# A change to a kernel

A Trainium2 kernel in raw Bass. Each change is traced through the code before it is run; then its result is given, and at the end why.

## The inputs

From the reference program:

~~~python
D_MODEL = 2048
BATCH = 1
SEQ = 256
DEPTH = 1
GRID_W = 64
CTX_LEN = 256
EPS = 1e-6
RWKV_HEADS = 16
RWKV_HEAD = 64
RWKV_DIM = RWKV_HEADS * RWKV_HEAD
DECAY_LORA = 96
AAA_LORA = 96
GATE_LORA = 256
N_DIR = 2
DECAY_SCALE = math.exp(-0.5)
LNX_EPS = 64e-5
MLA_HEADS = 16
Q_LORA = 512
KV_LORA = 512
QK_NOPE = 128
QK_ROPE = 64
V_HEAD = 128
ROPE_THETA = 10000.0
ATTN_SCALE = (QK_NOPE + QK_ROPE) ** -0.5
Q_BLOCK = 128
D_FF = 5632
CONV_W = 3
N_BRANCH = 2
RWKV_IN = 3 * RWKV_DIM + N_DIR * DECAY_LORA + N_DIR * AAA_LORA + GATE_LORA
MLA_IN = Q_LORA + KV_LORA + QK_ROPE
GATE_IN = N_BRANCH * D_MODEL
D_IN = RWKV_IN + MLA_IN + GATE_IN
RWKV_SPLITS = [RWKV_DIM, 2 * RWKV_DIM, 3 * RWKV_DIM,
               3 * RWKV_DIM + N_DIR * DECAY_LORA,
               3 * RWKV_DIM + N_DIR * (DECAY_LORA + AAA_LORA)]
DEPTH_2 = 2
D_POOL = D_MODEL // 2
D_ATTN = D_MODEL // 2
D_MIX = D_POOL + D_ATTN
POOL_WINDOWS = (2, 4, 8, 16)
N_POOL_GROUPS = len(POOL_WINDOWS)
O_POOL_V = 0
def setup_inputs(seed=0):
    out = dict(first_inputs(seed))
    for name, value in second_inputs(seed + 1).items():
        if name != "x":
            out[name + "_2"] = value
    return out
def setup_inputs(seed=0):
    import zlib
    import numpy as np
    out = dict(_drawn_inputs(seed))
    spreads = {}
    factors = {'norm_mix_pre': 4.66,
     'norm_mix_post': 8.0,
     'norm_ffn_pre': 6.715,
     'norm_ffn_post': 8.0,
     'rwkv_k_k': 46.211,
     'rwkv_k_a': 6.018,
     'rwkv_lnx_w': 38.494,
     'rwkv_lnx_b': 37.079,
     'mla_q_norm': 8.0,
     'mla_kv_norm': 8.0,
     'gate_b': 8.0,
     'ffn_conv_b': 8.0,
     'norm_w_2': 4.159,
     'pool_scale_2': 6.495,
     'q_norm_w_2': 8.0,
     'k_norm_w_2': 8.0,
     'lambda_q1_2': 3.711,
     'lambda_k1_2': 23.709,
     'lambda_k2_2': 7.969,
     'subln_w_2': 42.324}
    for name, (base, spread) in spreads.items():
        noise = np.random.default_rng([zlib.crc32(name.encode()), seed]).standard_normal(out[name].shape)
        drawn = base * np.exp(spread * noise) if base else spread * noise
        out[name] = __import__('jax').numpy.asarray(drawn.astype(out[name].dtype))
    for name, factor in factors.items():
        out[name] = (out[name] * factor).astype(out[name].dtype)
    return out
~~~

## The kernel

This version passes the check below. Parts that the changes do not touch are left out, as marked.

~~~python
from contextlib import ExitStack
import numpy as np
import concourse.bass as bass
from concourse import mybir
F32 = mybir.dt.float32
F32R = mybir.dt.float32r
ACT = mybir.ActivationFunctionType
ALU = mybir.AluOpType
AX = mybir.AxisListType
P = 128
D = 2048
DC = D // P
TOK = 256
T2 = 2 * TOK
N = 512
EPS = 1e-6
RW = 1024
LORA = 96
MLA0 = 3 * RW + 4 * LORA + 256
GATE0 = MLA0 + 512 + 512 + 64
ATTN_SCALE = (128 + 64) ** -0.5
DECAY_SCALE = float(np.exp(-0.5))
LNX_EPS = 64e-5
CH = 64
FF = 5632
DIFF_SCALE = 64 ** -0.5
LAM_INIT = [0.8 - 0.6 * float(np.exp(-0.3 * l)) for l in range(2)]
POOL_WINDOWS = (2, 4, 8, 16)
# ... lines 29 to 35 stand in the diff
PHASES = [("ckv", 1, 16, 4, 3), ("kpe", 1, 16, 1, 0), ("cq", 1, 16, 4, 3), ("mla", 8, 8, 7, 7),
          ("kv", 4, 16, 4, 3), ("r", 2, 16, 4, 3), ("lora", 1, 16, 4, 3), ("gl", 1, 16, 2, 1),
          ("rwkv", 8, 0, 0, 0), ("gate", 8, 16, 4, 3), ("rproj", 4, 8, 4, 3), ("mproj", 4, 16, 4, 3),
          ("wout", 4, 16, 4, 3), ("ffn0", 1, 32, 8, 6), ("ffn", 10, 48, 8, 18), ("ffn1", 1, 16, 0, 12)]
for _l in range(2):
    PHASES += [(f"poolv{_l}", 2, 16, 4, 3), (f"qkva{_l}", 1, 48, 12, 9), (f"poolg{_l}", 2, 16, 4, 3),
               (f"qkvb{_l}", 1, 48, 12, 9), (f"attng{_l}", 2, 16, 4, 3), (f"out{_l}", 4, 16, 4, 3)]
def _bases():
    chunk, block, done = {}, {}, {}
    c = b = d = 0
    for name, n, nc_, nb, nd in PHASES:
        chunk[name], block[name], done[name] = c, b, d
        c, b, d = c + n * nc_, b + n * nb, d + n * nd
# ... lines 49 to 61 stand in the diff
RED_FFN = [(RED_LATE - RED_MID) * (i + 1) // 10 - (RED_LATE - RED_MID) * i // 10 for i in range(10)]
VEC = [("b_ada", 96), ("mix_pre", 16), ("mix_post", 16), ("ffn_pre", 16), ("ffn_post", 16), ("gate_b", 32),
       ("conv_w0", 44), ("conv_w1", 44), ("conv_w2", 44), ("conv_b", 44), ("q_norm", 4), ("kv_norm", 4),
       ("mu", 30), ("b_ada_2", 96), ("norm_2", 32), ("pool_scale", 16), ("qn_2", 2), ("kn_2", 2),
       ("subln", 2), ("lambda", 8)]
VOFF, _o = {}, 0
for _n, _w in VEC:
    VOFF[_n] = _o
    _o += _w
VCOLS = _o
CONST = [("ident", 128), ("ones", 128), ("bones", 128), ("bmean", 128), ("eps", 2), ("one", 1),
         ("rot", 128), ("cos", 256), ("sin", 256), ("masks", 18 * 64), ("restart", 512), ("eye64", 64),
         ("invcnt", 1024), ("hsel", 2)]
COFF, _o = {}, 0
for _n, _w in CONST:
    COFF[_n] = _o
    _o += _w
CCOLS = _o
# ... lines 80 to 129 left out
def head_constants():
    c = np.zeros((P, HCOLS), np.float32)
    half, row = np.arange(P) // 64, np.arange(P) % 32
    for i, n in enumerate("qk"):
# ... lines 134 to 138 left out
def at(labels, label, it=0, base=0):
    return base + it * len(labels) + labels.index(label) + 1
def red_tile(n):
    if n < RED_OWN:
        return n
    return RED_OWN + (n - RED_OWN) // 2 if n < RED_BOTH else RED_OWN + (RED_BOTH - RED_OWN) // 2 + n - RED_BOTH
def red_first(m):
    return next(n for n in range(RED_ALL) if red_tile(n) == m)
class Own:
    def __init__(self, eng, sem):
        self.eng, self.sem, self.n = eng, sem, 0
    def then(self, ins):
        ins.then_inc(self.sem, 1)
        self.n += 1
        self.eng.wait_ge(self.sem, self.n)
def build(nc, A, out):
    ctx = ExitStack()
    with ctx:
        def sem(name):
            return ctx.enter_context(nc.semaphore(name))
        SBUF0 = 16512
        def sb(name, shape, kb, dt=F32):
            return nc.alloc_sbuf_tensor_at(name, shape, dt, offset=SBUF0 + int(kb * 1024))
        psum = ctx.enter_context(nc.psum_tensor("psum", [P, 8, 512], F32))
        PS = [psum[:, i, :] for i in range(8)]
# ... lines 164 to 170 stand in the diff
        ada_sb = sb("ada_sb", [P, 256], 40)
        sc = sb("sc", [P, DC, 32], 43)
        con = sb("con", [P, CCOLS], 45)
        vec = sb("vec", [P, VCOLS], 64.75)
        mod1 = sb("mod1", [P, 96, 2], 67)
        mod2 = sb("mod2", [P, 96, 2], 67.75)
        gain = sb("gain", [P, DC, 2], 68.5)
        cT = sb("cT", [P, 2, DC, 2], 68.75)
        mu_keep = sb("mu_keep", [P, 30], 69)
        mu_half = sb("mu_half", [P, 30], 69.125)
        lam = sb("lam", [P, 6], 69.25)
        smx = sb("smx", [P, 16], 69.375)
        spare = sb("spare", [P, 1], 69.625)
        D0 = 70
        hhi = sb("hhi", [P, 2, DC, TOK], D0 + 0, F32R)
        hlo = sb("hlo", [P, 2, DC, TOK], D0 + 32, F32R)
        xT = sb("xT", [P, DC, T2], D0 + 96)
# ... lines 188 to 218 left out
        cond_l = sb("cond_l", [P, 2, D], D0 + 121.75)
# ... lines 220 to 301 left out
        v2 = sb("v2", [P, 4, N], D0 + 112)
        pr = sb("pr", [P, 3, 2, T2], D0 + 120)
        red_a = [sb(f"red_a{i}", [P, HALF], D0 + 112 + 4 * i) for i in range(2)]
# ... lines 305 to 307 left out
        cond_c = sb("cond_c", [P, D], D0 + 88)
        junk_1 = sb("junk_1", [P, HALF], 60.5)
# ... lines 310 to 341 left out
        ada_in = [sem(f"ada_in{i}") for i in range(ADA_RAW)]
        ada_hin = [sem(f"ada_hin{i}") for i in range(8)]
        ada_used = sem("ada_used")
# ... lines 345 to 350 left out
        red_done = sem("red_done")
# ... lines 352 to 355 left out
        cond_in3 = sem("cond_in3")
# ... lines 357 to 409 left out
        s_lo = sem("s_lo")
# ... lines 411 to 444 left out
        def units_at(l, k, step):
            return [u for u, first in enumerate(STARTS[l]) if first + LAG[l][step] == k]
# ... lines 447 to 480 left out
        cond_keep = nc.dram_tensor("cond_keep", (P, 2, D), F32, kind="Internal").ap()
# ... lines 482 to 484 left out
        def _(sp):
# ... lines 486 to 494 left out
            def cols(w, col, n=N, r0=0):
# ... lines 496 to 499 left out
            def ada_group(g):
                col = (g + 4) % ADA_HEAD * N
                for kh in range(8):
                    n = 8 * g + kh
                    if n >= 8:
                        sp.wait_ge(ada_used, n - 7)
                    sp.dma_start(ada_head[:, kh, :, :], A["w_ada"][256 * kh:256 * kh + 256, col:col + N].rearrange("(a p) n -> p a n", p=P)).then_inc(ada_hin[kh], 16)
            for g in range(4):
                ada_group(g)
            for r0, r1, g in ((0, 2, 4), (2, 4, 5), (4, 6, 6), (6, 8, 7)):
                seg(cols(w_in, MLA0 + 512, N, r0), C0["ckv"], 2 * r0, 2 * (r1 - r0))
# ... lines 511 to 514 left out
            with sp.Fori(0, 8) as it:
                cu, cq_ = sp.snap(it * N), sp.snap(it * 384)
                seg(cols(A["w_ukv"], cu), C0["mla"] + it * 8, 0, 4)
                seg(cols(A["w_uq"], cq_, 384), C0["mla"] + it * 8, 4, 4)
            with sp.Fori(0, 4) as it:
                col = sp.snap(it * N + RW)
                seg(cols(w_in, col), C0["kv"] + it * 16, 0, 16)
            with sp.Fori(0, 2) as it:
                col = sp.snap(it * N)
# ... lines 524 to 526 left out
            with sp.Fori(0, 8) as it:
                col = sp.snap(it * N + GATE0)
                seg(cols(w_in, col), C0["gate"] + it * 16, 0, 16)
            for name, w in (("rproj", "w_rwkv_proj"), ("mproj", "w_mla_proj"), ("wout", "w_out")):
                n = 8 if name == "rproj" else 16
                with sp.Fori(0, 4) as it:
                    col = sp.snap(it * N)
                    seg(cols(A[w], col), C0[name] + it * n, 0, n)
            def down(row0, row1, c0, lc0):
                for n in range(4):
                    seg(lambda r: A["w_down"][bass.ds((row0, row1)[r], 256), n * N:n * N + N].rearrange("(a p) n -> p a n", p=P),
# ... lines 538 to 540 left out
            with sp.Fori(0, 10) as it:
                c = C0["ffn"] + it * 48
                col, r0, r1 = sp.snap(it * N + N), sp.snap(it * N), sp.snap(it * N + 256)
# ... lines 544 to 546 left out
            down(10 * N, 10 * N + 256, C0["ffn1"], 0)
            for l in range(2):
                w = A["w_in_2"][l]
                def pairs(name, col0):
                    with sp.Fori(0, 2) as it:
                        col = sp.snap(it * N + col0)
                        seg(cols(w, col), C0[f"{name}{l}"] + it * 16, 0, 16)
                def heads(it):
                    for i, col in enumerate((2048, 3072, 4096)):
                        seg(cols(w, it * N + col), C0[f"qkv{'ab'[it]}{l}"], 16 * i, 16)
# ... lines 557 to 561 left out
                with sp.Fori(0, 4) as it:
                    col = sp.snap(it * N)
                    seg(cols(A["w_out_2"][l], col), C0[f"out{l}"] + it * 16, 0, 16)
            for k0, k1 in ((0, 4), (4, 8), (8, 12), (12, 13), (13, 14), (14, 15), (15, 16)):
                sp.wait_ge(blk_free, B0["out1"] + k1)
                sp.dma_start(out[:, k0:k1, :], xall[:, k0:k1, TOK:T2]).then_inc(out_st, 16)
            sp.wait_ge(out_st, 7 * 16)
        @block.gpsimd
        def _(pool):
            for i in range(4):
                pool.dma_start(xT[:, 4 * i:4 * i + 4, :], A["xT"][:, 4 * i:4 * i + 4, :]).then_inc(xT_in[i], 16)
            def reduce_own(m0, m1):
                for m in range(m0, min(m1, RED_OWN)):
                    if m >= 3:
                        pool.wait_ge(red_done, m - 2)
                    pool.dma_start(red_own[m % 3][:, :], A["w_adaT"][m // 2 * P:m // 2 * P + P, m % 2 * HALF:m % 2 * HALF + HALF]).then_inc(own_in[m % 3], 16)
            def reduce_in(n0, n1, bufs=red_raw):
                for m in range(red_tile(n0 - 1) + 1, red_tile(n1 - 1) + 1):
                    pool.wait_ge(red_done, red_first(max(m - 1, RED_OWN)))
                    pool.dma_start(bufs[m % 2][:, :], A["w_adaT"][m // 2 * P:m // 2 * P + P, m % 2 * HALF:m % 2 * HALF + HALF]).then_inc(red_in[m % 2], 16)
# ... lines 582 to 588 stand in the diff
            pool.wait_ge(mla_dve, 8 * len(MLA_DVE))
            pool.dma_start(o_keep, oT[:, :, :]).then_inc(o_saved, 16)
            pool.dma_start(cond_e[:, 0:2, :], A["cond"][:, 0:2, :]).then_inc(cond_in, 16)
            pool.sem_inc(sh_free, 1)
            reduce_own(0, 2)
            n_red = 2
            pool.wait_ge(o_saved, 16)
            pool.dma_start(cond_e[:, 2, :], A["cond"][:, 2, :]).then_inc(cond_in, 16)
            base = 0
            for p_, n in enumerate((RED_KV, RED_KV, RED_KV, RED_R, RED_R, RED_LORA)):
                for m in range(4):
                    if p_:
                        reduce_own(n_red, base + (2 * m + 1) * n // 16 + 3)
                        n_red = base + (2 * m + 1) * n // 16 + 3
                    pool.wait_ge(sh_done, p_ * 4 + m + 2)
                    if p_ < 4:
# ... lines 605 to 610 stand in the diff
                if p_ == 0:
                    pool.wait_ge(cond_ready, 3)
                    pool.dma_start(cond_keep, cond_e[:, 1:3, :]).then_inc(cond_st, 16)
                base += n
                last = base + 3
                reduce_own(n_red, last)
                n_red = last
            pool.wait_ge(cond_st, 16)
            pool.wait_ge(sh_done, 29)
            def keys_in(k0, r0):
                pool.dma_start(k_t[:, :], rkv[bass.ds(k0, 1), :, :].rearrange("o p t -> p (o t)")).then_inc(rw_in, 16)
                pool.dma_start(pv[:, 0:7], A["pvec"][bass.ds(r0, 1), :, :].rearrange("o p t -> p (o t)")).then_inc(rw_in, 16)
            def lora_in(f0):
                pool.dma_start(lw2[0:LORA, 0:2, :], A["w2"][:, :, bass.ds(f0, P)]).then_inc(rw_in, 16)
                pool.dma_start(lw2[0:LORA, 2:4, :], A["a2"][:, :, bass.ds(f0, P)]).then_inc(rw_in, 16)
            def receptance_in(r0):
                pool.dma_start(r_t[:, :], rkv[bass.ds(r0, 1), :, TOK:T2].rearrange("o p t -> p (o t)")).then_inc(rw_in, 16)
# ... lines 628 to 633 left out
            pool.wait_ge(red_done, RED_EARLY)
            for c in range(ADA_RAW):
                ada_half("w_ada", ADA_HEAD * N, 0, 0, c)
            def pair(it, snap, last):
                f0, r0, v1 = snap(it * P), snap(it), snap(it + 17)
                f1, r1, k1 = snap(it * P + P), snap(it + 1), snap(it + 9)
                col, next_ = snap(it * N + ADA_HEAD * N), snap(it * N + ADA_HEAD * N + N)
# ... lines 641 to 651 left out
                for kh in range(ADA_RAW, 8):
                    ada_half("w_ada", col, it, 0, kh)
                if not last:
                    for kh in range(ADA_RAW):
                        ada_half("w_ada", next_, it + 1, 0, kh)
            with pool.Fori(0, 7) as it:
                pair(it, pool.snap, False)
            pair(7, int, True)
            pool.wait_ge(rw_dve, len(FIRST_DVE) + 8 * len(RW_DVE))
            pool.dma_start(pv2[:, :], A["pvec2"][8, :, :]).then_inc(rw_in2, 16)
            pool.wait_ge(rw_in, 9 * 5 * 16)
            pool.wait_ge(v_in, 8 * 16)
            pool.wait_ge(rw_in2, 8 * 2 * 16 + 16)
            pool.wait_ge(rw_dve, RW_END)
            pool.wait_ge(s_lo, 4)
            pool.dma_start(cond_l[:, :, :], cond_keep).then_inc(cond_in2, 16)
            pool.wait_ge(ada_used, 8 * (ADA_HEAD + 8 * ADA_PAIR))
            pool.wait_ge(w_used, C0["gate"] + 8)
# ... lines 670 to 681 stand in the diff
            pool.dma_start(hcon[:, :], A["hconsts"]).then_inc(hcon_in, 16)
            pool.wait_ge(hcon_in, 16)
            pool.wait_ge(crow_in, 16)
            for l in range(2):
                if l == 0:
                    pool.wait_ge(x1_done, 2 * DC)
                else:
                    pool.wait_ge(blk_free, B0["poolv1"])
                pool.dma_start(x2_keep[:, :, l * TOK:T2], xall[:, :, l * TOK:T2]).then_inc(x2_saved, 16)
                pool.wait_ge(x2_saved, 16 * l + 16)
                pool.wait_ge(n_lo, (3 + l) * DC + 8)
                pool.dma_start(pw[:, :, :, :], A["pool_w"][l].rearrange("g (k p) n -> p g k n", p=P)).then_inc(pw_in, 16)
                pool.wait_ge(pw_in, 16 * l + 16)
                if l == 0:
                    pool.dma_start(cond_a[:, :, :], cond_keep).then_inc(cond_in3, 16)
                    reduce_in(RED_LATE, RED_TURN, red_a)
                    pool.wait_ge(cond_in3, 16)
                    pool.wait_ge(at_dve[0], len(AT_DVE[0]))
                    pool.wait_ge(red_done, RED_TURN)
# ... lines 701 to 714 stand in the diff
                        pool.dma_start(xall[:, 8 * i:8 * i + 8, TOK:T2], x2_keep[:, 8 * i:8 * i + 8, TOK:T2]).then_inc(x2_in, 16)
                        pool.wait_ge(x2_in, 32 + 16 * i)
        @block.tensor
        def _(pe):
            def ada_mm(kh, src):
                for kk in range(2):
                    for nh in range(2):
                        t = 32 * (2 * kk + nh)
                        mm = pe.matmul(PS[4][t:t + 32, 0:256], sc[:, 2 * kh + kk, :], src[:, kk, nh * 256:nh * 256 + 256],
                                       start=(kh == 0), stop=(kh == 7), tile_position=(0, t))
# ... lines 725 to 731 stand in the diff
            def ada_final(g):
                pe.wait_ge(ada_out, g + 1)
                for m in range(2):
                    mm = pe.transpose(PS[4][:, 256 + m * P:256 + m * P + P], ada_sb[:, m * P:m * P + P], ident)
                mm.then_inc(ada_fin, 1)
            def seg(c0, lc0, nch, b0, nblk, product, each=True, ready=None, between=None, parts=None, back=0):
                for k in range(nch):
                    slot = (lc0 + k) % HL
                    pe.wait_ge(w_lo, c0 + lc0 + k + 1)
                    if ready is not None:
                        pe.wait_ge(n_lo, ready + k + 1)
                    if parts and k % parts[1] == 0:
                        pe.wait_ge(s_lo, parts[0] + k // parts[1] + 1)
                    for m in range(nblk):
                        if k == 0 and callable(each):
                            each(m)
                        elif k == 0 and each:
                            pe.wait_ge(blk_free, b0 + m - 3 - back)
                        pairs, dst, first = product(m, k, slot)
                        for i, (l, r) in enumerate(pairs):
# ... lines 752 to 801 left out
            pe.wait_ge(mod_ready, ADA_HEAD)
# ... lines 803 to 933 left out
            for it in range(8):
# ... lines 935 to 944 left out
                def from_keys(d):
# ... lines 946 to 948 left out
                    for b in range(2):
                        for i, l in enumerate((b_s[d], k_s[d])):
# ... lines 951 to 960 left out
                def level_b(d, l):
                    if l > 1:
                        act_at(f"X{d}{l - 1}")
                    elif d == 1:
# ... lines 965 to 1119 left out
                for i in range(1, 7):
# ... lines 1121 to 1129 left out
                    if i == 6:
                        ada_final(it + ADA_HEAD)
# ... lines 1132 to 1328 left out
        def _(act):
            own = Own(act, act_own)
            def hi(c0, lcs, width=N):
# ... lines 1332 to 1338 left out
            def ada_take(g):
                act.wait_ge(ada_used, g * 8 + 8)
# ... lines 1341 to 1360 left out
            def shifted_split(T, buf, shift, dst, after, width=N, then=None):
                for k in range(DC):
# ... lines 1363 to 1378 left out
                    if k >= 2:
                        hi(after, [LA + k - 2], width if LA + k - 2 >= 16 else N)
# ... lines 1381 to 1435 left out
            for it in range(8):
# ... lines 1437 to 1451 left out
                for m, dst in enumerate((k_sb[it % 2][:, 0, :], k_sb[it % 2][:, 1, :], v_sb[it % 2][:, 0:2, :], v_sb[it % 2][:, 2:4, :])):
# ... lines 1453 to 1467 left out
                for m, dst in enumerate((qn[it % 2][:, 0, :], qn[it % 2][:, 1, :], qraw[:, :])):
# ... lines 1469 to 1480 left out
            for it in range(4):
# ... lines 1482 to 1494 left out
                elif it == 1:
# ... lines 1496 to 1565 left out
            for it in range(8):
# ... lines 1567 to 1635 left out
                ada_take(it + ADA_HEAD)
# ... lines 1637 to 1642 left out
            for half, dst in enumerate((g_rwkv, g_mla)):
# ... lines 1644 to 1678 left out
            for it in range(4):
                c = C0["wout"] + it * 16
                if it == 0:
# ... lines 1682 to 1685 left out
                    act.wait_ge(s_lo, 4 + 8 + 4)
# ... lines 1687 to 1760 left out
            def out_square(q):
# ... lines 1762 to 1764 left out
                elif q >= 2:
                    act.wait_ge(n_add, A0[X3] + max(1, q - 2))
                act.activation(nsq6[:, q % 2, :], xall[:, q, :], ACT.Square).then_inc(n_sq, 1)
            for l in range(2):
# ... lines 1769 to 1791 left out
                def heads(it):
# ... lines 1793 to 1798 left out
                                act.wait_ge(at_pe[l], at(AT_PE[l], f"n{n - 4}", it))
                            done(act.activation(sq2[:, n % 4, ts], qk[:, n, ts], ACT.Square))
                    for i in range(3):
                        if i < 2:
                            hi(c, range(16 * i + LA, 16 * i + 16 + LA))
                            if it == 0 and i == 0:
                                act.wait_ge(pw_mm, 4 * l + 4)
                        else:
                            if l:
                                act.wait_ge(at_dve[l], at(AT_DVE[l], "z", it))
                            elif it:
                                act.wait_ge(red_done, RED_BOTH)
                            squares(range(4))
                            hi(c, range(32 + LA, 41))
                            squares((4, 5))
                            hi(c, range(41, 45))
                            squares((6, 7))
                            hi(c, range(45, 48))
# ... lines 1817 to 1824 stand in the diff
                            dst = qk[:, 4 * i + m, ts] if i < 2 else v2[:, m, :]
                            act.activation(dst, PS[m][:, 0:dst.shape[1]], ACT.Copy).then_inc(blk_free, 1)
                        if l == 0 and it == 0 and i == 0:
                            act.wait_ge(lam_mm, 1)
                            act.activation(lam[:, 0:4], PS[7][:, 256:260], ACT.Exp).then_inc(lam_e, 1)
                def turned(it, k):
                    for u in units_at(l, k, 3):
                        if last_of(l, u):
                            h = units[u][0]
                            act.wait_ge(at_pe[l], at(AT_PE[l], f"PV{u}", it))
                            act.activation(mix[:, it * 4 + 8 + h, t0:T2], PS[7][:, t0:T2], ACT.Copy)
                            done(act.activation(qk[:, h, t0:T2], PS[7][:, t0:T2], ACT.Square))
                    for u in units_at(l, k, 2):
                        nk = 2 if units[u][1] < 2 else 4
                        act.wait_ge(at_pe[l], at(AT_PE[l], f"T{u}", it))
                        done(act.activation(aTs[:, u % 2, 0:nk, :], PS[6][:, 0:nk * P].rearrange("p (k q) -> p k q", q=P), ACT.Copy))
                def attention(it, k):
                    for u in units_at(l, k, 0):
# ... lines 1843 to 1884 left out
                if l == 0:
                    act.wait_ge(s_lo, 24)
# ... lines 1887 to 1899 left out
        def _(dve):
            own = Own(dve, dve_own)
            def lo(c0, lcs, width=N):
# ... lines 1903 to 1906 left out
            def reduced(n, cond, junk, raw_=red_raw):
                m = red_tile(n)
                j, b, half = n - red_first(m), m // 2 - RED_OWN // 2, slice(m % 2 * HALF, m % 2 * HALF + HALF)
                mod, b, bias = (mod2, b, V("b_ada_2", b)) if b >= 0 else (mod1, 96 + b, V("b_ada", 96 + b))
                if n < RED_OWN:
                    dve.wait_ge(own_in[m % 3], 16 * (m // 3) + 16)
                else:
                    dve.wait_ge(red_in[m % 2], 16 * ((m - RED_OWN) // 2) + 16)
                before = max(n - len(junk) + 1, red_first(m - 1) + j + 1 if m % 2 else 0)
                if before > 0:
                    dve.wait_ge(red_done, before)
                acc = mod[:, b, j:j + 1]
                dve.tensor_tensor_reduce(junk[n % len(junk)], (red_own[m % 3] if n < RED_OWN else raw_[m % 2])[:, :], cond[j][:, half], 1.0,
                                         acc if m % 2 else bias, ALU.mult, ALU.add, acc).then_inc(red_done, 1)
            both_of = lambda buf: [buf[:, 0, :], buf[:, 1, :]]
# ... lines 1922 to 1945 left out
            def modulated(T, src, buf, rs, hi_of, lo_of, after, width=N, first=None):
# ... lines 1947 to 2080 left out
            def lo_reduced(c, conds, junk, n, skip=0, width=N, after=N, shifts=None):
                for i in range(skip, 16):
# ... lines 2083 to 2085 left out
                    for _ in range((i - skip + 1) * n // (16 - skip) - (i - skip) * n // (16 - skip)):
                        reduced(lo_reduced.n, conds, both_of(junk))
                        lo_reduced.n += 1
            lo_reduced.n = 0
            for it in range(4):
# ... lines 2091 to 2109 left out
                if it:
                    lo_reduced(c, [cond_e[:, 0, :]], junk_e, RED_KV, 4 if it == 1 else 0, shifts=(lambda m: kv_shift(it - 1, m)) if it > 1 else None)
            for it in range(2):
                lo_reduced(C0["r"] + it * 16, [cond_e[:, 0, :]], junk_e, RED_R, shifts=lambda m: r_shift(0, m) if it else kv_shift(3, m))
            lo_reduced(C0["lora"], [cond_e[:, 0, :]], junk_e, RED_LORA, after=256, shifts=lambda m: r_shift(1, m))
            c = C0["gl"]
            for i in range(16):
                lo(c, (LA + i,), N if LA + i >= 16 else 256)
# ... lines 2118 to 2122 left out
            assert lo_reduced.n == RED_EARLY
# ... lines 2124 to 2183 left out
            def inverse_step(then, d, i):
                if i == 0:
                    then(TT(hb(aT[d]), two(2 * d, 256), mask4(M_STRICT + 1 - d), ALU.mult))
                elif i == 1:
                    then(TT(hb(xinv[d]), two(2 * d, 0), mask4(M_FIRST + d), ALU.mult))
                elif i == 2:
                    then(TT(aT[d][:, :, :], aT[d][:, :, :], eye8, ALU.add))
                elif i == 3:
# ... lines 2192 to 2219 left out
            for it in range(8):
# ... lines 2221 to 2258 left out
                def ada(j):
                    ada_bias(it + ADA_HEAD + j, mod1, "b_ada", it * 4 + 4 * ADA_HEAD + 4 * j)
# ... lines 2261 to 2307 left out
            def split_lo(src, hi_, lo_, g, n=4):
# ... lines 2309 to 2311 left out
                TT(lo_[:, s, :], src[:, s, :], hi_[:, s, :].bitcast(F32), ALU.subtract).then_inc(s_lo, 1)
            def block_done(c_end, d0, m, nblk):
                if m < nblk - 1:
                    dve.wait_ge(blk_done, d0 + m + 1)
                else:
                    dve.wait_ge(w_used, c_end)
            lo(C0["gate"], (7,))
            for g in range(4):
                split_lo(y_all[:, 1:9, :], yhi, ylo, g, 2)
                lo(C0["gate"], (8 + 2 * g, 9 + 2 * g))
            lo(C0["gate"], range(16, 16 + LA))
            for it in range(1, 8):
                if it == 1:
                    lo(C0["gate"] + 16, range(LA, LA + 5))
                    dve.wait_ge(cond_in2, 16)
                lo_reduced(C0["gate"] + it * 16, both_of(cond_l), junk_l, RED_GATE, 5 if it == 1 else 0)
            dve.wait_ge(blk_free, B0["rproj"])
            for it in range(4):
                c = C0["rproj"] + it * 8
# ... lines 2331 to 2336 stand in the diff
                    block_done(c + 8, D1["rproj"] + it * 3, m, 4)
                    n = bass.ds(it * 4 + m, 1)
                    TT(mrg[:, n, :], PS[it % 2 * 4 + m][:, 0:TOK].unsqueeze(1), g_rwkv[:, n, :], ALU.mult).then_inc(blk_free, 1)
            dve.wait_ge(blk_free, B0["mproj"])
            for it in range(4):
                c = C0["mproj"] + it * 16
                lo(c, range(LA, 8))
                if it:
# ... lines 2345 to 2351 stand in the diff
                for m in range(4):
                    block_done(c + 16, D1["mproj"] + it * 3, m, 4)
                    n = bass.ds(it * 4 + m, 1)
                    TT(g_mla[:, n, :], PS[it % 2 * 4 + m][:, 0:TOK].unsqueeze(1), g_mla[:, n, :], ALU.mult).then_inc(blk_free, 1)
                    dve.wait_ge(blk_free, B0["mproj"] + it * 4 + m + 1)
                    t = TT(mrg[:, n, :], mrg[:, n, :], g_mla[:, n, :], ALU.add)
                    if m < 3:
                        own.then(t)
                t.then_inc(mg_done, 1)
            lo(C0["wout"], (3, 4, 5))
            split_lo(mrg, mhi, mlo, 3)
            dve.wait_ge(s_lo, ns[0])
            for it in range(4):
                lo_reduced(C0["wout"] + it * 16, both_of(cond_l), junk_l, RED_WOUT, 0 if it else 3)
            assert lo_reduced.n == RED_MID
            for m in range(4):
                dve.wait_ge(n_sq, Q0[WO] + 4 + m)
                TS(wo[:, 12 + m, :], PS[m][:, 0:TOK], 1.0, None, ALU.mult).then_inc(blk_free, 1)
# ... lines 2370 to 2382 left out
            dve.wait_ge(mod_ready, ADA_HEAD + 8 * ADA_PAIR)
# ... lines 2384 to 2422 left out
            def lo_ffn(c, lc0, n):
                for i in range(4):
                    lo(c, range(lc0 + 4 * i + LA, lc0 + 4 * i + 4 + LA))
                    for _ in range((i + 1) * n // 3 - i * n // 3 if i < 3 else 0):
                        reduced(lo_reduced.n, both_of(cond_l), both_of(junk_l))
                        lo_reduced.n += 1
            for it in range(10):
                c, d0 = C0["ffn"] + it * 48, D1["ffn"] + it * 18
                lo_ffn(c, 0, RED_FFN[it] // 2)
                conv(B0["ffn"] + it * 8, it + 1, c, lambda: add_up(c, 16, d0 + 3, 0))
                down(c, 16, d0 + 3, 1)
                dve.wait_ge(dn_free, it * 16 + 16)
                lo_ffn(c, 32, RED_FFN[it] - RED_FFN[it] // 2)
                gated(c + 48, d0 + 15, it + 1)
            for n in range(4):
                lo(C0["ffn1"], range(4 * n + LA, 4 * n + 2 + LA))
                if n:
                    dve.wait_ge(n_sq, Q0[YF] + n)
                    own.then(TT(nsqy[:, n - 1, 0:2, :], nsqy[:, n - 1, 0:2, :], nsqy[:, n - 1, 2:4, :], ALU.add))
                    TT(nsqy[:, n - 1, 0, :], nsqy[:, n - 1, 0, :], nsqy[:, n - 1, 1, :], ALU.add).then_inc(yf_add, 1)
                lo(C0["ffn1"], range(4 * n + 2 + LA, 4 * n + 4 + LA))
                add_up(C0["ffn1"], 0, D1["ffn1"], n)
            dve.wait_ge(dn_free, 176)
            residual(YF, lambda k: xall[:, k, TOK:T2], yffn, 80, "ffn_post", None)
            assert lo_reduced.n == RED_LATE
# ... lines 2448 to 2454 stand in the diff
                    norm_scale(X2, nrs6[:, TOK:T2], 2)
                else:
                    norm_scale(X3, nrs6[:, :])
                modulated(T2, lambda k: xall[:, k, :], nap6, nrs6, lambda k: hhi[:, :, k, :], lambda k: hlo[:, :, k, :], C0[f"poolv{l}"])
                if l == 0:
                    own.then(TT(lam[:, 0:4].rearrange("p (a b) -> p a b", b=1), V("lambda", 0, 8).rearrange("p (a b) -> p a b", b=2)[:, :, 0:1],
                                V("lambda", 0, 8).rearrange("p (a b) -> p a b", b=2)[:, :, 1:2], ALU.mult))
                    for i in range(2):
                        t = TS(sub2[:, i:i + 1], V("subln", i), 1.0 - LAM_INIT[i], None, ALU.mult)
                        if i == 0:
                            own.then(t)
                    t.then_inc(lam_pr, 1)
                T = T2 if l == 0 else TOK
                t0 = T2 - T
                units = UNITS[l]
                dve.wait_ge(n_lo, (3 + l) * DC + 8)
                dve.wait_ge(x2_saved, 16 * l + 16)
# ... lines 2472 to 2488 left out
                        dve.wait_ge(pw_mm, 4 * l + 2)
                    TT(pl[:, m, 0:T].rearrange("p (s t) -> p s t", t=TOK), sw[:, 1 - cur, sq_, 16:16 + TOK], x_[:, :, 16:16 + TOK], ALU.subtract).then_inc(pl_done, 1)
                    dve.wait_ge(pl_done, n + 1)
                def pooled(it, g):
                    dve.wait_ge(pw_mm, 4 * l + it * 2 + g + 1)
                    for j in range(2):
                        k = it * 4 + g * 2 + j
                        TS(mix[:, k, t0:T2], PS[5 + j][:, 0:T], V("pool_scale", 8 * l + k), None, ALU.mult).then_inc(pm_done, 1)
                def pool_steps(it, i):
                    if i in (0, 3, 6, 9):
                        window(it, i // 3)
                    if i in (8, 14):
                        pooled(it, (8, 14).index(i))
                def done(ins, label, it):
                    ins.then_inc(at_dve[l], 1)
                    dve.wait_ge(at_dve[l], at(AT_DVE[l], label, it))
                def late(n):
# ... lines 2506 to 2519 stand in the diff
                            dve.wait_ge(at_act[l], at(AT_ACT[l], f"sq{b}", it))
                            dve.wait_ge(at_pe[l], at(AT_PE[l], f"r{b // 2}", it))
# ... lines 2522 to 2529 stand in the diff
                            pool_steps(1, i)
                        late((i + 1) * late_n[0] // 16 - i * late_n[0] // 16)
                    if it == 0:
                        for i in range(2):
                            t = TS(rotw[:, i, :], rot, V(("qn_2", "kn_2")[i], l), None, ALU.mult)
                        t.then_inc(rotw_ok, 1)
                    if l:
                        done(dve.memset(sq2[:, :, 0:TOK], 0.0), "z", it)
                    for i in range(16):
                        lo(c, (16 + LA + i,))
                        late((i + 1) * late_n[1] // 16 - i * late_n[1] // 16)
                    if l == 0 and it == 0:
                        dve.wait_ge(lam_e, 1)
                        for i in range(2):
                            own.then(TT(lam[:, 4 + i:5 + i], lam[:, 2 * i:2 * i + 1], lam[:, 2 * i + 1:2 * i + 2], ALU.subtract))
                            own.then(TS(lam[:, 4 + i:5 + i], lam[:, 4 + i:5 + i], LAM_INIT[i], None, ALU.add))
                    for i in range(32 + LA, 45):
                        lo(c, (i,))
                        late(late_n[2] // 10)
# ... lines 2549 to 2590 left out
                def gates(name, it):
# ... lines 2592 to 2596 left out
                    for k in range(32):
# ... lines 2598 to 2602 left out
                        if k == 17:
                            gated(0)
                        if it == 1 and k == 31:
                            ns[0] += 1
                            dve.wait_ge(s_hi, ns[0])
                            TT(mixlo0[:, :, t0:T2], mix[:, 0:2, t0:T2], mixhi0[:, :, t0:T2].bitcast(F32), ALU.subtract).then_inc(s_lo, 1)
                    gated(1)
                lo(C0[f"poolv{l}"], range(LA + 14, 16 + LA))
                for i in range(16):
                    lo(C0[f"poolv{l}"] + 16, (LA + i,))
                    pool_steps(0, i)
                    if l == 0 and i == 8:
                        dve.wait_ge(cond_in3, 16)
                    if l == 0 and i >= 8:
                        late(RED_VALUES // 8)
                heads(0)
                dve.wait_ge(pm_done, 8 * l + 8)
                gates("poolg", 0)
# ... lines 2621 to 2634 stand in the diff
                                add_square(X3, q, nsq6, nacc6[:, :])
                    if it == 0 or l and it == 2:
                        dve.wait_ge(x2_in, 16 * l + 16 + 8 * it)
                    for m in range(4):
                        block_done(c + 16, D1[f"out{l}"] + it * 3, m, 4)
                        n = bass.ds(it * 4 + m, 1)
                        gate = lambda j: mod2[:, bass.ds(it * 4 + 48 * l + 32 + m, 1), j:j + 1].rearrange("p a b -> p (a b)")
                        if l == 0:
                            own.then(STT(xall[:, n, 0:TOK], PS[m][:, 0:TOK].unsqueeze(1), gate(1), xall[:, n, 0:TOK], ALU.mult, ALU.add))
                        STT(xall[:, n, TOK:T2], PS[m][:, T - TOK:T].unsqueeze(1), gate(0), xall[:, n, TOK:T2], ALU.mult, ALU.add).then_inc(blk_free, 1)
                if l == 0:
                    for it in range(4):
                        out_add(it, LA)
                else:
                    for it in range(3):
                        out_add(it, LA)
                    out_add(3, 0)
                dve.wait_ge(blk_free, B0[f"out{l}"] + 16)
def layout(x):
# ... lines 2654 to 2686 left out
    return {"consts": constants(), "hconsts": head_constants(), "vec": vec, "pvec": pvec, "pvec2": pvec2, "cT": cT, "xT": feature_major(np.concatenate([x["ctx"][0], x["x"][0]], 0)), "ctx_2T": feature_major(x["ctx_2"][0]),
# ... lines 2688 to 2691 left out
            "w_adaT": np.ascontiguousarray(np.concatenate([x["w_ada"][0][:, 16 * N:], w_ada_2], 1).T), "cond": cond, "w_in_2": x["w_in_2"], "pool_w": x["pool_w_2"], "w_out_2": x["w_out_2"]}
# ... lines 2693 to 2702 left out
~~~

## The check

Each version is built for the chip and then run in the instruction-level simulator with its race detector on. The run must end, and the outputs must be finite and agree with the reference within bounds. A version can fail by a data race, a semaphore race, a deadlock, NaN or inf, wrong values, a read of memory that it has not written, or a refusal by the build. The simulator fills memory that was never written with NaN and refuses most reads of bytes that still belong to an earlier tile.

## Change 1, to the kernel above

~~~diff
--- before.py
+++ after.py
@@ -29,7 +29,7 @@
 RAW = 4
 HL = 4
 LA = 3
-ADA_RAW = 2
+ADA_RAW = 3
 ADA_HEAD = 8
 ADA_PAIR = 1
 HALF = D // 2
@@ -49,13 +49,13 @@
     return chunk, block, done
 C0, B0, D1 = _bases()
 RED_FIRST = 8
-RED_KV, RED_R, RED_LORA, RED_GATE, RED_MPROJ, RED_WOUT = 16, 3, 10, 7, 4, 8
+RED_KV, RED_R, RED_LORA, RED_GATE, RED_RPROJ, RED_MPROJ, RED_WOUT = 15, 3, 13, 7, 1, 5, 8
 RED_EARLY = 3 * RED_KV + 2 * RED_R + RED_LORA
-RED_PROJ = RED_EARLY + 7 * RED_GATE + 4 * RED_MPROJ
+RED_PROJ = RED_EARLY + 7 * RED_GATE + 4 * RED_RPROJ + 4 * RED_MPROJ
 RED_MID = RED_PROJ + 4 * RED_WOUT
 RED_OWN, RED_BOTH = 64, 64 + 320
 RED_ALL = RED_BOTH + 32
-RED_VALUES, RED_A, RED_B, RED_C = 8, (10, 20, 10), (21, 21, 0), (2, 20, 10)
+RED_VALUES, RED_A, RED_B, RED_C = 8, (13, 22, 10), (21, 21, 0), (0, 11, 11, 10)
 RED_TURN = RED_BOTH - sum(RED_B)
 RED_LATE = RED_TURN - sum(RED_A) - RED_VALUES
 assert RED_EARLY == RED_OWN and sum(RED_C) == RED_ALL - RED_BOTH
@@ -164,7 +164,7 @@
         raw = sb("raw", [P, RAW, 2, N], 0)
         whi = sb("whi", [P, HL, N], 16, F32R)
         wlo = sb("wlo", [P, HL, N], 24, F32R)
-        ada_raw = [sb(f"ada_raw{i}", [P, 2, N], kb) for i, kb in enumerate((32, 36))]
+        ada_raw = [sb(f"ada_raw{i}", [P, 2, N], kb) for i, kb in enumerate((32, 36, 60.5))]
         red_raw = [sb(f"red_raw{i}", [P, HALF], 32 + 4 * i) for i in range(2)]
         red_own = [sb(f"red_own{i}", [P, HALF], kb) for i, kb in enumerate((32, 36, 60.5))]
         ada_head = sb("ada_head", [P, 8, 2, N], 70 + 64)
@@ -582,7 +582,8 @@
             def ada_half(w, col, it, j, kh):
                 c = 8 * j + kh
                 if not isinstance(it, int) or it > 0 or c >= ADA_RAW:
-                    pool.wait_ge(ada_used, 8 * ADA_PAIR * it + c - ADA_RAW + 1 + 8 * ADA_HEAD)
+                    before = c - ADA_RAW if c >= ADA_RAW else next(k for k in range(7, 0, -1) if k % ADA_RAW == c) - 8
+                    pool.wait_ge(ada_used, 8 * it + before + 1 + 8 * ADA_HEAD)
                 if not isinstance(it, int):
                     pool.sem_inc(pool_gate, 1)
                 pool.dma_start(ada_raw[c % ADA_RAW][:, :, :], A[w][256 * kh:256 * kh + 256, bass.ds(col, N)].rearrange("(a p) n -> p a n", p=P)).then_inc(ada_in[c % ADA_RAW], 16)
@@ -605,6 +606,8 @@
                         pool.dma_start(rkv[p_ * 4 + 8 + m, :, :], sh_out[:, m, :]).then_inc(sh_st[m], 16)
                     else:
                         pool.dma_start(rkv[p_ * 4 - 16 + m, :, TOK:T2], sh_out[:, m, 0:TOK]).then_inc(sh_st[m], 16)
+                reduce_own(n_red, base + n)
+                n_red = max(n_red, base + n)
                 for m in range(4):
                     pool.wait_ge(sh_st[m], p_ * 16 + 16)
                 pool.sem_inc(sh_free, 1)
@@ -670,12 +673,13 @@
             reduce_in(RED_EARLY, RED_EARLY + 4 + 2 * RED_GATE)
             pool.wait_ge(cond_in2, 16)
             pool.dma_start(oT[:, :, :], o_keep).then_inc(o_in, 16)
-            reduce_in(RED_EARLY + 4 + 2 * RED_GATE, RED_EARLY + 7 * RED_GATE + 4)
+            reduce_in(RED_EARLY + 4 + 2 * RED_GATE, RED_EARLY + 7 * RED_GATE + 3)
             pool.wait_ge(o_in, 16)
+            reduce_in(RED_EARLY + 7 * RED_GATE + 3, RED_EARLY + 7 * RED_GATE + 6)
             pool.wait_ge(s_lo, 4 + 8)
             pool.dma_start(x1[:, :, :], A["xT"][:, :, TOK:T2]).then_inc(x1_in, 16)
             pool.wait_ge(x1_in, 16)
-            reduce_in(RED_EARLY + 7 * RED_GATE + 4, RED_LATE)
+            reduce_in(RED_EARLY + 7 * RED_GATE + 6, RED_LATE)
             pool.wait_ge(u_lo, 44)
             pool.wait_ge(red_done, RED_LATE)
             pool.dma_start(xall[:, :, 0:TOK], A["ctx_2T"]).then_inc(crow_in, 16)
@@ -701,14 +705,14 @@
                     pool.dma_start(cond_b[:, :], cond_keep[:, 0, :]).then_inc(cond_in3, 16)
                     reduce_in(RED_TURN, RED_BOTH, red_b)
                     pool.wait_ge(cond_in3, 32)
-                else:
-                    pool.dma_start(cond_c[:, :], cond_keep[:, 0, :]).then_inc(cond_in3, 16)
-                    reduce_in(RED_BOTH, RED_ALL, red_a)
-                    pool.wait_ge(cond_in3, 48)
                 pool.wait_ge(at_dve[l], 2 * len(AT_DVE[l]))
                 if l == 0:
                     pool.dma_start(xall[:, :, :], x2_keep).then_inc(x2_in, 16)
                     pool.wait_ge(x2_in, 16)
+                    pool.wait_ge(s_lo, 24)
+                    pool.dma_start(cond_c[:, :], cond_keep[:, 0, :]).then_inc(cond_in3, 16)
+                    reduce_in(RED_BOTH, RED_ALL)
+                    pool.wait_ge(cond_in3, 48)
                 else:
                     for i in range(2):
                         pool.wait_ge(w_used, C0["out1"] + 16 * i)
@@ -725,7 +729,7 @@
                 mm.then_inc(ada_used, 1)
             def ada_half(it, j, kh):
                 c = 8 * j + kh
-                pe.wait_ge(ada_in[c % ADA_RAW], (it * 8 * ADA_PAIR // ADA_RAW + c // ADA_RAW + 1) * 16)
+                pe.wait_ge(ada_in[c % ADA_RAW], (it * len(range(c % ADA_RAW, 8, ADA_RAW)) + c // ADA_RAW + 1) * 16)
                 if kh == 0:
                     pe.wait_ge(mod_ready, it * ADA_PAIR + ADA_HEAD + j)
                 ada_mm(kh, ada_raw[c % ADA_RAW])
@@ -1817,8 +1821,8 @@
                             act.wait_ge(at_pe[l], at(AT_PE[l], "n7", it))
                             done(act.activation(rs2[:, :], PS[5][:, :], ACT.Sqrt, bias=C("eps", 0, 1), scale=1.0 / 64))
                             hi(c, range(48, 48 + LA))
-                        if it == 0 and i == 2:
-                            act.wait_ge(red_done, (RED_TURN, RED_ALL)[l])
+                        if l == 0 and it == 0 and i == 2:
+                            act.wait_ge(red_done, RED_TURN)
                         for m in range(4):
                             block_done(c + 16 * i + 16, d0 + 3 * i, m, 4)
                             ts = slice(t0 if i == 0 else 0, T2)
@@ -2331,6 +2335,9 @@
                 for j in range(2):
                     lo(c, range(LA + 4 * j, LA + 4 * j + 4))
                     split_lo(oT, ohi, olo, (2 * it + j + 6) % 8, 2)
+                    if j:
+                        reduced(lo_reduced.n, both_of(cond_l), [junk_1[:, :]])
+                        lo_reduced.n += 1
                 if it == 0:
                     dve.wait_ge(s_lo, ns[0])
                 for m in range(4):
@@ -2345,7 +2352,7 @@
                     split_lo(mrg, mhi, mlo, it - 1)
                 for i in range(8, 16):
                     lo(c, (i,))
-                    if i % 2:
+                    if i % 2 or i == 8:
                         reduced(lo_reduced.n, both_of(cond_l), [junk_1[:, :]])
                         lo_reduced.n += 1
                 lo(c, range(16, 16 + LA))
@@ -2448,7 +2455,7 @@
             dve.wait_ge(red_done, RED_LATE)
             for l in range(2):
                 if l == 1:
-                    dve.wait_ge(red_done, RED_BOTH)
+                    dve.wait_ge(red_done, RED_ALL)
                 gains(mod2, 48 * l + 16, V("norm_2", 16 * l, 16))
                 if l == 0:
                     norm_scale(X2, nrs6[:, 0:TOK])
@@ -2506,14 +2513,12 @@
                     for _ in range(n):
                         if lo_reduced.n < RED_TURN:
                             reduced(lo_reduced.n, both_of(cond_a), [junk_1[:, :]], red_a)
-                        elif lo_reduced.n < RED_BOTH:
+                        else:
                             reduced(lo_reduced.n, [cond_b[:, :], cond_a[:, 1, :]], [junk_1[:, :]], red_b)
-                        else:
-                            reduced(lo_reduced.n, [cond_c[:, :]], [junk_1[:, :]], red_a)
                         lo_reduced.n += 1
                 def heads(it):
                     c = C0[f"qkv{'ab'[it]}{l}"]
-                    late_n = (RED_A, RED_B)[it] if l == 0 else (RED_C, (0, 0, 0))[it]
+                    late_n = (RED_A, RED_B)[it] if l == 0 else (0, 0, 0)
                     def ropes(bs):
                         for b in bs:
                             g = V("qn_2" if b < 4 else "kn_2", l)
@@ -2522,8 +2527,8 @@
                             own.then(STT(rope2[:, 0, :], qk[:, b, TOK:T2], g, cos, ALU.mult, ALU.mult))
                             own.then(TT(rope2[:, 1, :], PS[(4, 6, 7, 4)[b // 2]][:, b % 2 * TOK:b % 2 * TOK + TOK], sin, ALU.mult))
                             done(TT(qk[:, b, TOK:T2], rope2[:, 0, :], rope2[:, 1, :], ALU.add), f"t{b}", it)
-                    if l != it:
-                        dve.wait_ge(cond_in3, 32 + 16 * l)
+                    if l == 0 and it:
+                        dve.wait_ge(cond_in3, 32)
                     for i in range(16):
                         lo(c, (LA + i,))
                         if it == 0:
@@ -2621,14 +2626,17 @@
                 heads(1)
                 gates("attng", 1)
                 dve.wait_ge(sg_done, 16 * l + 16)
-                if l:
-                    dve.wait_ge(red_done, RED_ALL)
                 def out_add(it, ahead):
                     c = C0[f"out{l}"] + it * 16
+                    if l == 0 and it == 1:
+                        dve.wait_ge(cond_in3, 48)
                     for i in range(13 + ahead):
                         if it == 0 and i % 2 == 0 and i < 14:
                             split_lo(mix[:, :, t0:T2], mixhi[:, :, t0:T2], mixlo[:, :, t0:T2], i // 2 + 1, 2)
                         lo(c, (LA + i,))
+                        for _ in range((i + 1) * RED_C[it] // 16 - i * RED_C[it] // 16 if l == 0 else 0):
+                            reduced(lo_reduced.n, [cond_c[:, :]], [junk_1[:, :]])
+                            lo_reduced.n += 1
                         if l == 0 and it and i in (4, 7, 10, 13):
                             q = 4 * it - 5 + (i - 1) // 3
                             if q:
~~~

### Trace

1. The hunks, in order.
 - Constants: ADA_RAW 2 to 3; RED_KV 15, RED_LORA 13, a new RED_RPROJ 1, RED_MPROJ 5; RED_A (13, 22, 10); RED_C (0, 11, 11, 10), so RED_MID, RED_PROJ and RED_LATE move.
 - `ada_raw` gets a third 4 KiB buffer at 60.5, and with it a third `ada_in` semaphore.
 - Pool `ada_half`: new `ada_used` wait. PE `ada_half`: new `ada_in` count.
 - Pool shift loop: `reduce_own(n_red, base + n)` before the `sh_st` waits.
 - Pool gate/proj: the `reduce_in` ranges are cut differently around `o_in` and `x1_in`.
 - Pool heads: cond_c and tiles of RED_BOTH..RED_ALL move to the end of l == 0, into `red_raw`.
 - ACT: the RED_ALL wait is dropped for l == 1.
 - DVE: one value per rproj iteration, five per mproj iteration, `red_done` RED_ALL at l == 1, `late` loses a branch, and `out_add` of l == 0 does RED_C.

2. Totals. RED_EARLY = 45 + 6 + 13 = 64 = RED_OWN, so the assert holds. RED_PROJ = 64 + 49 + 4 + 20 = 137 and RED_MID = 137 + 32 = 169. RED_TURN = 384 - 42 = 342. RED_LATE = 342 - 45 - 8 = 289, where the old value was 342 - 40 - 8 = 294. RED_FFN sums to 120, 12 for each of ten iterations. sum(RED_C) = 32 = 416 - 384. The mproj loop gives i = 8, 9, 11, 13, 15, five values. All asserts agree.

3. Pool `ada_half`. Do the slots wait for their last reader? For c >= 3 the wait is 8 it + c - 3 + 1 + 64, so chunk c - 3 is consumed. For c = 0, 1, 2 the `next` gives k = 6, 7, 5, the last chunks of the previous group in slots 0, 1, 2, and the wait is 8(it-1) + k + 1 + 64. Each is exact. In the Fori body the `pool_gate` increments made by `ada_half` are 5 + 3 = 8, as 6 + 2 = 8 before.

4. PE count. Slots 0, 1, 2 receive 3, 3, 2 DMAs per group; `len(range(c % 3, 8, 3))` gives 3, 3, 2. At it = 7, c = 5: (7*2 + 1 + 1)*16 = 256, the sixteenth load of slot 2. A slot's next load follows `ada_used` of the previous one, so no two DMAs in flight share a semaphore.

5. Bytes at 60.5. CCOLS = 3909 floats = 15636 bytes from 45 KiB, ending at 60.27. 60.5 to 64.5 is clear of `con` and of `vec` at 64.75. `red_own[2]` is finished since Pool waits `red_done >= RED_EARLY` before the first `ada_half`. `junk_1` is first written in rproj, after `red_in` of tiles that Pool issued behind its `ada_used` wait. Other residents of 60.5 in the omitted allocations are not visible.

6. `reduce_own(n_red, base + n)`. Could it block `sh_free`? At p_ = 0 it issues tiles 2..14, the last waiting `red_done >= 12`. Those values belong to kv it = 1, and the next shift comes in it = 2. At p_ = 1 it issues 24..29, waiting up to 27, inside the same DVE call as the shifts already waited for. At p_ = 3, n_red is 49 and the range to 48 is empty; `max` keeps 49. At p_ = 5 it issues 59..63, waiting up to 61. No cycle.

7. Proj ranges. Tiles 64..72, then 73..89, then after `o_in` 90..91, then after `x1_in` 92..176. Tile 90 waits `red_done >= 114`, met by value 113 in rproj it = 0. Tile 91 waits 116, met by value 115 in it = 2. Value 116 in it = 3 reads tile 90. `s_lo >= 12` needs rproj's last split, which precedes value 116. Values 117..119 are in tiles 90, 91, and 120 needs tile 92, after x1, whose load needs nothing from mproj. Closed.

8. The hand-over at RED_LATE. Both ends of `reduce_in` use `red_tile(n - 1)`, and between RED_OWN and RED_BOTH a tile serves two values. Does 289 fall on a tile boundary? 289 - 64 = 225 is odd. `red_tile(288)` = 64 + 112 = 176 and `red_tile(289)` = 64 + 225 // 2 = 176 too. With the old 294 the offset was 230, even, and a tile began there.
 - Pool `reduce_in(RED_EARLY + 7 * RED_GATE + 6, RED_LATE)` loads tile 176 with the default `bufs=red_raw`, into `red_raw[0]`.
 - Pool `reduce_in(RED_LATE, RED_TURN, red_a)` starts at `red_tile(288) + 1` = 177, so tile 176 is never put in `red_a`.
 - DVE's FFN loop ends after value 288, as `assert lo_reduced.n == RED_LATE` demands. Value 289 is made by `late`, with `reduced(lo_reduced.n, both_of(cond_a), [junk_1[:, :]], red_a)`, reading `raw_[m % 2]` = `red_a[0]`.

9. Does a wait rescue or stop it? The wait is `red_in[0] >= 16*56 + 16` = 912, met already by the load into `red_raw[0]`. The `red_done >= 289` wait is met. The first load into `red_a[0]` is tile 178, which waits `red_done >= red_first(177)` = 290, so it comes after value 289 has read. No hang, and no race with that DMA: the read is always of old contents. The mid cut is sound: 342 - 64 = 278 is even, and RED_BOTH starts a tile.

10. What is in those bytes? `red_a[0]` is D0+112 to D0+116. `xT` spans D0+96 to D0+128 and was filled by DMA at the start, so the bytes have been written and are not the NaN fill. The addresses are reused by design in this kernel, so the content is finite leftovers of an earlier phase. An unordered last writer is not indicated: DVE has waited `x2_saved` from Pool, whose chain covers the FFN.

11. Consequence. m = 176 gives b = 88 - 32 = 56, j = 289 - 288 = 1. `mod2[:, 56, 1]` is started as bias plus leftovers times cond, and tile 177 adds the proper second half to it. Chunk 56 = 48 + 8 is layer 1's block below the gain at 48 + 16, hence its shift, chunk 8, for the context column (the gate uses j = 1 for 0:TOK). Layer 1's normalised input covers T2 columns, so through 128 features of that input the context keys and values carry it into the result. Leftover activations in place of weights make this a large error.

12. Remaining places. The RED_C tiles start at 224; `s_lo >= 24` = 4 + 8 + 4 + 8 is met in out it = 0, and DVE waits `cond_in3 >= 48` at it = 1, so no cycle. `red_raw` is loaded and read under one name there. Layer 1 waits `red_done >= RED_ALL` before `gains`, which replaces the removed waits.

13. Weighing. The counts, slots and waits of the new ring and moved loads close. The odd RED_LATE is certain on every schedule: one modulation value is computed from a buffer that was never given its tile. Nothing blocks and nothing is unwritten, so the run is expected to end with finite but wrong outputs. A checker that minded the old owner of the bytes would report it as a stale read, a lesser possibility.

Verdict before the run: it gives wrong values (chance of passing: 4 in 100).

### Result

The version read memory that it had not written, or went out of bounds.

~~~text
RuntimeError: Attempt to read data for sbuf tensor red_a0_221 (id: 178) accessed memory that's potentially conflicting with
  - xall_208 (line 161, 
~~~

## Trying a fix

Step 8 found it: value 289 reads `red_a[0]`, while tile 176 went to `red_raw[0]`. The message names red_a0_221 against xall_208, and is cut after that owner's line 161. RED_LATE must fall on a tile boundary; one value less in RED_A gives 290.

~~~diff
--- before.py
+++ after.py
@@ -56,5 +56,5 @@
 RED_OWN, RED_BOTH = 64, 64 + 320
 RED_ALL = RED_BOTH + 32
-RED_VALUES, RED_A, RED_B, RED_C = 8, (13, 22, 10), (21, 21, 0), (0, 11, 11, 10)
+RED_VALUES, RED_A, RED_B, RED_C = 8, (13, 21, 10), (21, 21, 0), (0, 11, 11, 10)
 RED_TURN = RED_BOTH - sum(RED_B)
 RED_LATE = RED_TURN - sum(RED_A) - RED_VALUES
~~~

RED_LATE becomes 342 - 44 - 8 = 290, so values 288 and 289 of tile 176 both run in the FFN from `red_raw[0]`, and 290 begins tile 177 in `red_a[1]`. RED_FFN sums to 121, and `lo_ffn` delivers 13 as 6 + 7. RED_TURN stays 342. The main risk is a second fault in left-out layouts, likely around cond_c at D0+88 or the third ring buffer. Chance of passing: 80 in 100.

The patched version passed the check.

The pass confirms that the stale read is gone and no second fault shows; the patched version was not run on a chip. The patch cures the fault and adds no wait. It gives up one value of the change's `RED_A`, which moves into the FFN loop. By the arithmetic, taking that value from the first entry, 13, would serve as well. The risk named around cond_c guessed at left-out layouts, and the run bears none out.

## Why change 1 failed

Between `RED_OWN` and `RED_BOTH` a tile serves two values, so a cut between two buffer pairs needs `RED_LATE - RED_OWN` even. No assert asks for it. Before the change it was 230, even only by the choice of constants, and the `red_in` wait counts loads without telling which buffer they filled. By the code, a chip would multiply old bytes into `mod2[:, 56, 1]`, a wrong modulation value (not run).

The trace in hindsight. Steps 8 and 9 reached the cause, and their numbers recount correctly. Step 10 went wrong in what it drew from "the bytes have been written and are not the NaN fill": the run was taken to continue. On what the bytes hold, it tested only for the NaN fill and for finiteness. The other stated rule of the check, refusal of a read of bytes that still belong to an earlier tile, decides here. `red_a` is declared by `sb` as its own tensor at D0 + 112, and step 9 had shown that no DMA fills `red_a[0]` before that read.

Step 10 named only `xT` for those bytes, from its printed span, and left the later owner open; it is `xall`, whose allocation is left out. Step 13 named the stale read but ranked it as "a lesser possibility", when it is met first and stops the run ahead of any comparison. The patched version passed with the tile boundary alone restored, which bears out steps 8 and 9.

To carry over. When constants move the point at which a load stream switches buffers, check that the point falls on a tile boundary if one tile serves several values. If a buffer is read before its own load, this check refuses most reads of another tensor's bytes, before any output is compared.
